# A change to a kernel

A Trainium2 kernel in Tile for eight cores. Each change is traced through the code before it is run; then its result is given, and at the end why.

## The inputs

From the reference program:

~~~python
D_MODEL = 1024
BATCH = 1
SEQ = 256
DEPTH = 2
N_MIXERS = 2
N_CONV_LAYERS = (DEPTH + 1) // 2
N_POOL_LAYERS = DEPTH // 2
CONV_WIDTH = 3
POOL_WINDOWS = (2, 4, 8, 16)
N_POOL_GROUPS = len(POOL_WINDOWS)
POOL_GROUP_W = D_MODEL // N_POOL_GROUPS
N_KEYS = 128
N_EXPERTS = N_KEYS * N_KEYS
PEER_HEADS = 8
PEER_TOPK = 16
D_QUERY = 256
D_HALF = D_QUERY // 2
TOK_CHUNK = 128
N_MOD = 6
EPS = 1e-6
kernel_name = "hybrid_shortconv_pool_peer_adaln"
_drawn_inputs = setup_float32
def setup_float32(seed: int = 0) -> dict:
    key = jax.random.key(0)
    ks = jax.random.split(key, 20)
    D = D_MODEL
    nrm = lambda k, shape, s: jax.random.normal(k, shape, jnp.float32) * s
    inv = D ** -0.5
    return {
        "x": nrm(ks[0], (BATCH, SEQ, D), 1.0),
        "c": nrm(ks[1], (BATCH, D), 1.0),
        "norm1_g": 1.0 + nrm(ks[2], (DEPTH, D), 0.05),
        "norm2_g": 1.0 + nrm(ks[3], (DEPTH, D), 0.05),
        "w_mod": nrm(ks[4], (DEPTH, D, N_MOD * D), 0.5 * inv),
        "b_mod": nrm(ks[5], (DEPTH, N_MOD * D), 0.02),
        "conv_w_in": nrm(ks[6], (N_CONV_LAYERS, D, 3 * D), inv),
        "conv_w": nrm(ks[7], (N_CONV_LAYERS, CONV_WIDTH, D), CONV_WIDTH ** -0.5),
        "conv_w_out": nrm(ks[8], (N_CONV_LAYERS, D, D), inv),
        "pool_w_in": nrm(ks[9], (N_POOL_LAYERS, D, D), inv),
        "pool_w_grp": nrm(ks[10], (N_POOL_LAYERS, N_POOL_GROUPS, POOL_GROUP_W, POOL_GROUP_W), POOL_GROUP_W ** -0.5),
        "pool_scale": 1.0 + nrm(ks[11], (N_POOL_LAYERS, D), 0.1),
        "pool_w_out": nrm(ks[12], (N_POOL_LAYERS, D, D), inv),
        "peer_w_q": nrm(ks[13], (DEPTH, D, PEER_HEADS * D_QUERY), inv),
        "peer_k1": nrm(ks[14], (DEPTH, N_KEYS, D_HALF), D_HALF ** -0.5),
        "peer_k2": nrm(ks[15], (DEPTH, N_KEYS, D_HALF), D_HALF ** -0.5),
        "peer_u": nrm(ks[16], (DEPTH, N_EXPERTS, D), inv),
        "peer_v": nrm(ks[17], (DEPTH, N_EXPERTS, D), 0.5),
        "final_g": 1.0 + nrm(ks[18], (D,), 0.05),
    }
def setup_float32(seed=0):
    import zlib
    import numpy as np
    out = dict(_drawn_inputs(seed))
    spreads = {}
    factors = {}
    for name, (base, spread) in spreads.items():
        noise = np.random.default_rng([zlib.crc32(name.encode()), seed]).standard_normal(out[name].shape)
        drawn = base * np.exp(spread * noise) if base else spread * noise
        out[name] = __import__('jax').numpy.asarray(drawn.astype(out[name].dtype))
    for name, factor in factors.items():
        out[name] = (out[name] * factor).astype(out[name].dtype)
    return out
def setup_inputs():
    return {k: jnp.asarray(v).astype(jnp.bfloat16) for k, v in setup_float32(0).items()}
~~~

## The kernel

This version passes the check below. Lines that stand in the diff are not repeated here, as marked.

~~~python
import contextlib
import numpy as np
import concourse.bass as bass
from concourse import mybir
BF = mybir.dt.bfloat16
F32 = mybir.dt.float32
I32 = mybir.dt.int32
ACT = mybir.ActivationFunctionType
OP = mybir.AluOpType
AX = mybir.AxisListType
ENG = mybir.EngineType
GROUPS = [list(range(8))]
ALL = ("core_a", "core_b", "hbm")
EPS = 1e-6
WINDOWS = (2, 4, 8, 16)
IN_FLIGHT = 4
BLOCKS = ((0, 2, 16), (2, 8, 5), (8, 16, 1))
NCAND = sum((hi - lo) * n for lo, hi, n in BLOCKS)
def input_shard_spec():
    return {
        "conv_w": (None, None, ALL),
        "conv_w_out": (None, None, ALL),
        "pool_w_in": (None, None, ALL),
        "pool_w_out": (None, None, ALL),
        "peer_w_q": (None, None, ALL),
        "peer_u": (None, ALL, None),
        "peer_v": (None, ALL, None),
    }
def kernel(tc, ins, outs):
    nc = tc.nc
    out = outs[0]
    pid = nc.sync.partition_id()
    cnt = np.zeros((8, 128, 260), np.float32)
    for r in range(8):
        g = r // 2
        cnt[r, :, 0:256] = 1.0 / np.minimum(np.arange(256) + 1, WINDOWS[g])
        for s in range(4):
            cnt[r, :, 256 + s] = 1.0 if s <= g else 0.0
    cnt_dram = nc.inline_tensor(cnt, name="pool_cnt")
    with contextlib.ExitStack() as es:
        W = es.enter_context(tc.sbuf_pool(name="w", bufs=1))
        PU = es.enter_context(tc.psum_pool(name="pu", bufs=2))
# ... lines 43 to 49 stand in the diff
        def dep(a, b):
            tc.add_manual_dep(a.ins, b.ins.name, mybir.DependencyInfo(mybir.DependencyClass.Sync, mybir.DependencyReason.DATA), reason="throttle")
        def load(dst, src, after=None):
            i = nc.sync.dma_start(out=dst, in_=src)
            if len(loads) >= IN_FLIGHT:
                dep(i, loads[-IN_FLIGHT])
            if after is not None:
# ... lines 57 to 62 stand in the diff
        xin = T([128, 2, 1024], BF, "xin", tag="grecv0")
        x_src = ins["x"][0, :, :].rearrange("(i p) d -> p i d", p=128)
        wm_src = [ins["w_mod"][l, :, :].rearrange("(k p) n -> p k n", p=128) for l in range(2)]
        wma = T([128, 8, 256], BF, "wma", tag="wp")
# ... lines 67 to 73 stand in the diff
        nc.scalar.dma_start(out=rowb[32:40, :], in_=ins["final_g"][:].rearrange("(k p) -> k p", p=128))
        nc.scalar.dma_start(out=rowb[40:48, :], in_=ins["pool_scale"][:, :].rearrange("o (k p) -> (o k) p", p=128))
        nc.scalar.dma_start(out=rowb[48:51, :], in_=ins["conv_w"][0, :, :])
        ident = T([128, 128], BF, "ident")
        nc.gpsimd.memset(ident[:], 1.0)
        nc.gpsimd.affine_select(out=ident[:], in_=ident[:], compare_op=OP.is_equal, fill=0.0, base=0,
                                pattern=[[-1, 128]], channel_multiplier=1)
        ones = T([128, 128], BF, "ones")
        nc.vector.memset(ones[:], 1.0)
        iota_r = T([128, 128, 8], BF, "iota_r")
        nc.gpsimd.iota(iota_r[:], pattern=[[1, 128], [0, 8]], base=0, channel_multiplier=0, allow_small_or_imprecise_dtypes=True)
        idx_n = T([128, 2, 128], I32, "idx_n")
        nc.gpsimd.iota(idx_n[:], pattern=[[0, 2], [1, 128]], base=0, channel_multiplier=0)
        idx_c = T([128, NCAND], I32, "idx_c")
        off = 0
        for lo, hi, n in BLOCKS:
            m = (hi - lo) * n
            nc.gpsimd.iota(idx_c[:, off:off + m].rearrange("p (a b) -> p a b", b=n), pattern=[[16, hi - lo], [1, n]], base=16 * lo, channel_multiplier=0)
            off += m
        iota16 = T([128, 16], I32, "iota16")
        nc.gpsimd.iota(iota16[:], pattern=[[1, 16]], base=0, channel_multiplier=0)
        def gather(every, mine, pattern="R p f -> S p R f"):
            with tc.collective(replica_groups=GROUPS, shared_outs=[every[:]], sems=1) as cc:
                (recv,) = cc.sems
                inc = cc.remote_dma_broadcast_einops(every[:], mine[:], remote_sem=recv, repeat=pattern)
                cc.wait_inc(recv, inc, acquire=[every[:]])
        def alltoall(dst, src, pattern="R p S f -> S p R f"):
            with tc.collective(replica_groups=GROUPS, shared_outs=[dst[:]], sems=1) as cc:
                (recv,) = cc.sems
                inc = cc.remote_dma_broadcast_einops(dst[:], src[:], remote_sem=recv, rearrange=pattern)
                cc.wait_inc(recv, inc, acquire=[dst[:]])
        def rsqrt(dst, src, name):
            n = src.shape[-1]
            ms = T([128, n], F32, f"ms_{name}", tag=f"ms{n}")
            t = T([128, n], F32, f"nt_{name}", tag=f"nt{n}")
            nc.vector.tensor_scalar(ms[:], src, 1.0 / 1024, EPS, op0=OP.mult, op1=OP.add)
            yi = dst.bitcast(I32)
            nc.vector.tensor_scalar(yi, ms[:].bitcast(I32), 1, 0x7fffffff, op0=OP.logical_shift_right, op1=OP.bitwise_xor)
            nc.vector.tensor_scalar(yi, yi, 0x5f3759df - 0x7fffffff, None, op0=OP.add)
            for _ in range(2):
                nc.vector.tensor_tensor(t[:], dst, dst, OP.mult)
                nc.vector.scalar_tensor_tensor(t[:], t[:], -0.5, ms[:], op0=OP.mult, op1=OP.mult)
                nc.vector.scalar_tensor_tensor(dst, t[:], 1.5, dst, op0=OP.add, op1=OP.mult)
        pca = PS.tile([128, 104], BF, name="pca", tag="s")
        nc.tensor.transpose(pca[:], rowa[:], ident[0:104, 0:104])
        ca = T([128, 104], F32, "ca")
        nc.vector.tensor_copy(ca[:], pca[:])
        th = T([128, 8], F32, "th")
        nc.scalar.activation(th[:], ca[:, 96:104], ACT.Tanh, scale=0.5)
        nc.vector.tensor_scalar(th[:], th[:], 0.5, 0.5, op0=OP.mult, op1=OP.add)
        cact = T([128, 8], BF, "cact")
        nc.vector.tensor_tensor(cact[:], th[:], ca[:, 96:104], OP.mult)
        def gemv(wm, n, name):
            ps = PS.tile([128, n], F32, name="pmod", tag="s")
            for j in range(n):
# ... lines 129 to 138 stand in the diff
        rst = T([128, 2], F32, "rst")
        nc.scalar.activation(junk[:, 0, :], xin[:, 0, :], ACT.Square, accum_out=ssum[:, 0:1])
        nc.vector.scalar_tensor_tensor(junk[:, 1, :], xin[:, 1, :], 1.0, xin[:, 1, :], op0=OP.mult, op1=OP.mult, accum_out=ssum[:, 1:2])
# ... lines 142 to 152 stand in the diff
        load(xown_in[:], ins["x"][0, bass.ds(pid * 32, 32), :])
# ... lines 154 to 166 stand in the diff
        scale_col(A0[:], ma[:, 8:16], 0)
        h0 = T([128, 8, 256], BF, "h0", tag="grecv1")
        for q in range(2):
            pt = PT.tile([128, 4, 256], BF, name="pt", tag="pt")
            for k in range(4):
                for i in range(2):
                    nc.tensor.transpose(pt[:, k, i * 128:(i + 1) * 128], xn[:, i, (4 * q + k) * 128:(4 * q + k + 1) * 128], ident[:])
            for k in range(4):
                kk = 4 * q + k
                if k % 2 == 0:
                    nc.vector.tensor_scalar(h0[:, kk, :], pt[:, k, :], A0[:, kk:kk + 1], ma[:, kk:kk + 1], op0=OP.mult, op1=OP.add)
                else:
                    nc.scalar.activation(h0[:, kk, :], pt[:, k, :], ACT.Identity, scale=A0[:, kk:kk + 1], bias=ma[:, kk:kk + 1])
        pb = PU.tile([128, 256], F32, name="pb", tag="u")
        pcu = PU.tile([128, 2, 256], F32, name="pcu", tag="u")
        for q, dst in ((1, pcu[:, 0, :]), (2, pcu[:, 1, :]), (0, pb[:])):
            for k in range(8):
                nc.tensor.matmul(dst, cwin[:, q, k, :], h0[:, k, :], start=k == 0, stop=k == 7)
        cg = T([128, 256], F32, "cg", tag="f0")
        nc.scalar.copy(cg[:], pcu[:, 0, :])
        v = T([128, 272], F32, "v", tag="f1")
        nc.vector.memset(v[:, 0:2], 0.0)
        nc.vector.tensor_tensor(v[:, 2:258], cg[:], pcu[:, 1, :], OP.mult)
        cv = T([128, 272], F32, "cv", tag="f2")
        nc.vector.tensor_scalar(cv[:, 0:256], v[:, 0:256], cb[:, 48:49], None, op0=OP.mult)
        nc.vector.scalar_tensor_tensor(cv[:, 0:256], v[:, 1:257], cb[:, 49:50], cv[:, 0:256], op0=OP.mult, op1=OP.add)
        nc.vector.scalar_tensor_tensor(cv[:, 0:256], v[:, 2:258], cb[:, 50:51], cv[:, 0:256], op0=OP.mult, op1=OP.add)
        gs = T([128, 256], BF, "gs")
        nc.vector.tensor_tensor(gs[:], cv[:, 0:256], pb[:], OP.mult)
        ga = T([128, 8, 256], BF, "ga", tag="gsend1")
        gather(ga, gs)
        px = PS.tile([128, 8, 32], BF, name="px", tag="s")
        for k in range(8):
# ... lines 200 to 206 stand in the diff
            n = x.shape[-1]
# ... lines 208 to 214 stand in the diff
            ys = T([128, 8, 32], BF, f"ys{l}", tag="ys")
# ... lines 216 to 221 stand in the diff
            nc.gpsimd.tensor_tensor(xa[:], xr[:], bc(a, 32), OP.mult)
            sq = T([128, 8, 32], BF, "sq")
            nc.scalar.activation(sq[:], xr[:], ACT.Square)
            ps = PS.tile([128, 32], F32, name="pn", tag="s")
            for k in range(8):
                nc.tensor.matmul(ps[:], ones[:], sq[:, k, :], start=k == 0, stop=k == 7)
            r = T([128, 32], F32, "rstd")
            rsqrt(r[:], ps[:], "n")
            rb = r[:].unsqueeze(1).to_broadcast([128, 8, 32])
            if b is None:
                nc.vector.tensor_tensor(dst, xa[:], rb, OP.mult)
            else:
                nc.vector.tensor_tensor(xa[:], xa[:], rb, OP.mult)
                nc.vector.tensor_tensor(dst, xa[:], bc(b, 32), OP.add)
        mb = T([128, 32], F32, "mb")
# ... lines 237 to 469 stand in the diff
        wins = [T([128, 272], F32, f"win{s}", tag=f"f{s % 2}") for s in range(2)]
        up = T([128, 272], F32, "up", tag="f2")
        for t in (up, *wins):
            nc.gpsimd.memset(t[:, 0:16], 0.0)
        nc.vector.tensor_copy(up[:, 16:272], pup[:])
        src = up
        for s in range(4):
            dst = wins[s % 2]
            n = 1 << s
            nc.vector.scalar_tensor_tensor(dst[:, 16:272], src[:, 16 - n:272 - n], cnt_sb[:, 256 + s:257 + s], src[:, 16:272], op0=OP.mult, op1=OP.add)
            src = dst
        nc.vector.tensor_tensor(src[:, 16:272], src[:, 16:272], cnt_sb[:, 0:256], OP.mult)
        pooled = T([128, 256], BF, "pooled", tag="gs")
# ... lines 483 to 490 stand in the diff
        for k in range(8):
            j, b = k // 2, k % 2
            nc.tensor.transpose(pf[32 * j:32 * j + 32, b * 128:(b + 1) * 128], fin[:, k, :], ident[:])
        fo = T([128, 256], BF, "fo", tag="gs")
        nc.vector.tensor_copy(fo[:], pf[:])
        fall = T([128, 8, 256], BF, "fall", tag="hT")
        gather(fall, fo)
        for j in range(4):
            eng = nc.sync if j % 2 == 0 else nc.scalar
            eng.dma_start(out=out[0, :, j * 256:(j + 1) * 256].rearrange("(r t) f -> t r f", r=8), in_=fall[32 * j:32 * j + 32])
~~~

## The check

Each version is built for the chip and then run in the instruction-level simulator with its race detector on. The run must end, and the outputs must be finite and agree with the reference within bounds. A version can fail by a data race, a semaphore race, a deadlock, NaN or inf, wrong values, a read of memory that it has not written, or a refusal by the build. The simulator fills memory that was never written with NaN and refuses most reads of bytes that still belong to an earlier tile. Tile gives a tile its slot at its first write; tiles of one tag take their slots in the order in which the code first writes them, while other ready work may be reordered; a deadlock over slots is found when the kernel is built. The race detector takes semaphore waits and drains, with what follows from them, as order. Queue order serves between TensorE's matmuls and transposes, except in the row-tile case below; on another engine it does not order a compute instruction's write after an earlier compute instruction's read, whatever the distance. It also counts as data races, when nothing orders them, two engines on one PSUM bank and 32-partition quadrant, reads included; two matmuls from different row tiles of one tiling mode into one bank and quadrant; and two Pool instructions in which different Q7 cores both read or both write the same 16 partitions, the cores being counted from each operand's start partition. A wait on an engine's compute instruction covers its earlier compute instructions. Most reads of SBUF or PSUM bytes last written under another tensor's name are refused, padding included.

## Change 1, to the kernel above

~~~diff
--- before.py
+++ after.py
@@ -43,7 +43,7 @@
         PT = es.enter_context(tc.psum_pool(name="pt", bufs=2))
         PV = es.enter_context(tc.psum_pool(name="pv", bufs=2))
         PS = es.enter_context(tc.psum_pool(name="ps", bufs=2))
-        es.enter_context(tc.manual_schedule(engines={ENG.SP}))
+        es.enter_context(tc.manual_schedule())
         def T(shape, dt, name, tag=None, bufs=1):
             return W.tile(shape, dt, name=name, tag=tag or name, bufs=bufs)
         loads = []
@@ -57,6 +57,9 @@
                 dep(i, after)
             loads.append(i)
             return i
+        warm = T([128, 1], F32, "warm")
+        nc.vector.memset(warm[:], 0.0)
+        nc.scalar.activation(warm[:], warm[:], ACT.Gelu)
         rowa = T([104, 128], BF, "rowa")
         nc.scalar.dma_start(out=rowa[96:104, :], in_=ins["c"][:, :].rearrange("o (k p) -> (o k) p", p=128))
         nc.scalar.dma_start(out=rowa[0:96, :], in_=ins["b_mod"][:, :].rearrange("l (k p) -> (l k) p", p=128))
@@ -67,7 +70,7 @@
         load(xin[:, 0, :], x_src[:, 0, :])
         load(xin[:, 1, :], x_src[:, 1, :])
         for k in range(0, 8, 4):
-            load(wma[:, k:k + 4, :], wm_src[0][:, k:k + 4, bass.ds(pid * 256, 256)])
+            wma_in = load(wma[:, k:k + 4, :], wm_src[0][:, k:k + 4, bass.ds(pid * 256, 256)])
         rowb = T([51, 128], BF, "rowb")
         nc.scalar.dma_start(out=rowb[0:16, :], in_=ins["norm1_g"][:, :].rearrange("l (k p) -> (l k) p", p=128))
         nc.scalar.dma_start(out=rowb[16:32, :], in_=ins["norm2_g"][:, :].rearrange("l (k p) -> (l k) p", p=128))
@@ -129,10 +132,10 @@
                 for k in range(8):
                     nc.tensor.matmul(ps[:, j:j + 1], wm[:, k, j * 128:(j + 1) * 128], cact[:, k:k + 1], start=k == 0, stop=k == 7)
             mine = T([128, n], F32, f"mm_{name}")
-            i = nc.vector.tensor_copy(mine[:], ps[:])
+            nc.vector.tensor_copy(mine[:], ps[:])
             every = T([128, 8, n], F32, f"me_{name}")
             gather(every, mine)
-            return every, i
+            return every
         ssum = T([128, 2], F32, "ssum")
         xn = T([128, 2, 1024], BF, "xn", tag="gsend0")
         junk = T([128, 2, 1024], BF, "junk", tag="hT")
@@ -142,11 +145,11 @@
         rsqrt(rst[:], ssum[:], "x")
         nc.scalar.activation(xn[:, 0, :], xin[:, 0, :], ACT.Copy, scale=rst[:, 0:1])
         nc.vector.tensor_scalar(xn[:, 1, :], xin[:, 1, :], rst[:, 1:2], None, op0=OP.mult)
-        mod0a, gate0 = gemv(wma, 2, "0a")
+        mod0a = gemv(wma, 2, "0a")
         cwin = T([128, 3, 8, 128], BF, "cwin", tag="act")
         cw_src = ins["conv_w_in"][0, :, :].rearrange("(k p) n -> p k n", p=128)
         for n, q in enumerate((1, 2, 0)):
-            load(cwin[:, q, :, :], cw_src[:, :, bass.ds(pid * 128 + 1024 * q, 128)], after=gate0 if n == 1 else None)
+            load(cwin[:, q, :, :], cw_src[:, :, bass.ds(pid * 128 + 1024 * q, 128)], after=wma_in if n == 1 else None)
         cwo = T([128, 8, 128], BF, "cwo", tag="pwo")
         load(cwo[:], ins["conv_w_out"][0, :, :].rearrange("(k p) n -> p k n", p=128))
         xown_in = T([32, 1024], BF, "xown_in", tag="po0")
@@ -154,13 +157,48 @@
         wmb = T([128, 8, 512], BF, "wmb", tag="wm")
         for k in range(0, 8, 4):
             load(wmb[:, k:k + 4, :], wm_src[0][:, k:k + 4, bass.ds(pid * 512 + 2048, 512)])
+        def load_q(l):
+            wq = T([128, 8, 256], BF, f"wq{l}", tag="wq")
+            kin = T([128, 2, 128], BF, f"kin{l}", tag="kin")
+            src = ins["peer_w_q"][l, :, :].rearrange("(k p) n -> p k n", p=128)
+            for k in range(0, 8, 4):
+                load(wq[:, k:k + 4, :], src[:, k:k + 4, :])
+            load(kin[:, 0, :], ins["peer_k1"][l, :, :])
+            load(kin[:, 1, :], ins["peer_k2"][l, :, :])
+            return wq, kin
+        uT = [T([128, 16, 8, 128], BF, f"uT{l}") for l in range(2)]
+        vv = [None, None]
+        un = [[], []]
+        def load_u(l, n):
+            un[l].append(T([128, 1024], BF, "un", bufs=3))
+            load(un[l][n][:], ins["peer_u"][l, n * 128:(n + 1) * 128, :])
+        def load_v(l, n):
+            if n == 0:
+                vv[l] = T([128, 16, 1024], BF, f"vv{l}", tag="vv")
+            load(vv[l][:, n, :], ins["peer_v"][l, n * 128:(n + 1) * 128, :])
+        def flip(l, n, eng="act"):
+            pt = PT.tile([128, 8, 128], BF, name="pt", tag="pt")
+            for k in range(8):
+                nc.tensor.transpose(pt[:, k, :], un[l][n][:, k * 128:(k + 1) * 128], ident[:])
+            if eng == "act":
+                nc.scalar.copy(uT[l][:, n], pt[:])
+            else:
+                nc.vector.tensor_copy(uT[l][:, n], pt[:])
+        q0 = load_q(0)
+        for n in range(6):
+            load_u(0, n)
+        for n in range(6, 16):
+            load_u(0, n)
+            load_v(0, n - 6)
+        for n in range(10, 16):
+            load_v(0, n)
+        def scale_col(dst, m, g0):
+            nc.vector.tensor_scalar(dst, m, 1.0, None, op0=OP.add)
+            nc.vector.tensor_tensor(dst, dst, cb[:, g0:g0 + 8], OP.mult)
         pcb = PS.tile([128, 51], BF, name="pcb", tag="s")
         nc.tensor.transpose(pcb[:], rowb[:], ident[0:51, 0:51])
         cb = T([128, 51], F32, "cb")
         nc.vector.tensor_copy(cb[:], pcb[:])
-        def scale_col(dst, m, g0):
-            nc.vector.tensor_scalar(dst, m, 1.0, None, op0=OP.add)
-            nc.vector.tensor_tensor(dst, dst, cb[:, g0:g0 + 8], OP.mult)
         ma = T([128, 16], F32, "ma")
         nc.vector.tensor_tensor(ma[:], mod0a[:].rearrange("p r j -> p (r j)"), ca[:, 0:16], OP.add)
         A0 = T([128, 8], F32, "A0")
@@ -200,7 +238,7 @@
             nc.tensor.transpose(px[:, k, :], xown_in[:, k * 128:(k + 1) * 128], ident[0:32, 0:32])
         xr = T([128, 8, 32], F32, "xr")
         nc.scalar.copy(xr[:], px[:])
-        mod0b, _ = gemv(wmb, 4, "0b")
+        mod0b = gemv(wmb, 4, "0b")
         def bc(col, n):
             return col.unsqueeze(2).to_broadcast([128, 8, n])
         def add_gated(y, gate, x):
@@ -208,7 +246,7 @@
             tmp = T([128, 8, n], F32, "addg", tag=f"addg{n}")
             nc.vector.tensor_tensor(tmp[:], y, bc(gate, n), OP.mult)
             nc.vector.tensor_tensor(x, x, tmp[:], OP.add)
-        def columns_out(w, a, gate, l):
+        def columns_out(w, a, gate, l, fill=None):
             py = PU.tile([128, 256], F32, name="py", tag="u")
             for k in range(8):
                 nc.tensor.matmul(py[:], w[:, k, :], a[:, k, :], start=k == 0, stop=k == 7)
@@ -216,6 +254,8 @@
             nc.vector.tensor_copy(ys[:], py[:].rearrange("p (r t) -> p r t", r=8))
             yr = T([128, 8, 32], BF, f"yr{l}", tag="yr")
             alltoall(yr, ys)
+            if fill:
+                fill()
             add_gated(yr[:], gate, xr[:])
         def normed(dst, a, b):
             xa = T([128, 8, 32], F32, "xa")
@@ -237,233 +277,266 @@
         nc.vector.tensor_tensor(mb[:], mod0b[:].rearrange("p r j -> p (r j)"), ca[:, 16:48], OP.add)
         A02 = T([128, 8], F32, "A02")
         scale_col(A02[:], mb[:, 16:24], 16)
-        columns_out(cwo, ga, mb[:, 0:8], 0)
-        def fold_keys(l):
-            wq = T([128, 8, 256], BF, f"wq{l}", tag="wq")
-            kin = T([128, 2, 128], BF, f"kin{l}", tag="kin")
-            src = ins["peer_w_q"][l, :, :].rearrange("(k p) n -> p k n", p=128)
-            for k in range(0, 8, 4):
-                load(wq[:, k:k + 4, :], src[:, k:k + 4, :])
-            load(kin[:, 0, :], ins["peer_k1"][l, :, :])
-            load(kin[:, 1, :], ins["peer_k2"][l, :, :])
-            pk = PT.tile([128, 2, 128], BF, name="pk", tag="pt")
+        def fold_keys(l, wq, kin):
+            pk = PS.tile([128, 2, 128], BF, name="pk", tag="s")
             for s in range(2):
                 nc.tensor.transpose(pk[:, s, :], kin[:, s, :], ident[:])
             kT = T([128, 2, 128], BF, f"kT{l}", tag="kT")
             nc.scalar.copy(kT[:], pk[:])
             wp = T([128, 8, 2, 128], BF, f"wp{l}", tag="wp")
+            wqT = []
             for s in range(2):
-                wqT = T([128, 8, 128], BF, f"wqT{l}{s}", tag="wqT")
+                wqT.append(T([128, 8, 128], BF, f"wqT{l}{s}", tag=("po0", "grecv1")[s]))
                 pq = PT.tile([128, 8, 128], BF, name="pq", tag="pt")
                 for k in range(8):
                     nc.tensor.transpose(pq[:, k, :], wq[:, k, s * 128:(s + 1) * 128], ident[:])
-                nc.scalar.copy(wqT[:], pq[:])
+                nc.scalar.copy(wqT[s][:], pq[:])
+                yield wp
+            for s in range(2):
                 for h in range(2):
                     pw = PT.tile([128, 4, 128], F32, name="pw", tag="pt")
                     for k in range(4):
-                        nc.tensor.matmul(pw[:, k, :], wqT[:, 4 * h + k, :], kT[:, s, :], start=True, stop=True)
+                        nc.tensor.matmul(pw[:, k, :], wqT[s][:, 4 * h + k, :], kT[:, s, :], start=True, stop=True)
                     nc.scalar.copy(wp[:, 4 * h:4 * h + 4, s, :], pw[:])
-            return wp
-        uT = [None, None]
-        vv = [None, None]
-        def load_u(l):
-            uT[l] = T([128, 16, 8, 128], BF, f"uT{l}")
-            src = ins["peer_u"][l, :, :].rearrange("(n p) d -> p n d", p=128)
-            for n in range(16):
-                un = T([128, 1024], BF, "un", bufs=3)
-                load(un[:], src[:, n, :])
-                pt = PT.tile([128, 8, 128], BF, name="pt", tag="pt")
+                yield wp
+        class Half:
+            def __init__(self, l, i):
+                self.l, self.i = l, i
+            def R(self, shape, dt, name):
+                return T(shape, dt, f"{name}{self.l}{self.i}", tag=f"{name}{self.i}")
+            def scores(self, hT, wp):
+                self.ps = PS.tile([128, 2, 128], F32, name="sc", tag="s")
                 for k in range(8):
-                    nc.tensor.transpose(pt[:, k, :], un[:, k * 128:(k + 1) * 128], ident[:])
-                if l == 0 and n % 2 == 1:
-                    nc.vector.tensor_copy(uT[l][:, n], pt[:])
-                else:
-                    nc.scalar.copy(uT[l][:, n], pt[:])
-        def load_v(l):
-            vv[l] = T([128, 16, 1024], BF, f"vv{l}", tag="vv")
-            src = ins["peer_v"][l, :, :].rearrange("(n p) d -> p n d", p=128)
-            for n in range(16):
-                load(vv[l][:, n, :], src[:, n, :])
-        def topk(hT, wp, l, i):
-            def R(shape, dt, name):
-                return T(shape, dt, f"{name}{l}{i}", tag=f"{name}{i}")
-            ps = PS.tile([128, 2, 128], F32, name="sc", tag="s")
-            for k in range(8):
-                nc.tensor.matmul(ps[:], hT[:].rearrange("p r (j i) k -> p i (r j) k", i=2)[:, i, :, k], wp[:, k], start=k == 0, stop=k == 7)
-            sp = R([128, 2, 128], I32, "sp")
-            nc.vector.scalar_tensor_tensor(sp[:], ps[:].bitcast(I32), -128, idx_n[:], op0=OP.bitwise_and, op1=OP.bitwise_or)
-            spf = sp[:].bitcast(F32)
-            v16 = R([128, 2, 16], F32, "v16")
-            tmp = R([128, 2, 128], F32, "tmp")
-            for s in range(2):
-                nc.vector.max(v16[:, s, 0:8], spf[:, s, :])
-            for s in range(2):
-                nc.vector.match_replace(tmp[:, s, :], v16[:, s, 0:8], spf[:, s, :], -3.0e38)
-            for s in range(2):
-                nc.vector.max(v16[:, s, 8:16], tmp[:, s, :])
-            cand = R([128, NCAND], F32, "cand")
-            off = 0
-            for lo, hi, n in BLOCKS:
-                m = (hi - lo) * n
-                nc.vector.tensor_tensor(cand[:, off:off + m].rearrange("p (a b) -> p a b", b=n),
-                                        v16[:, 0, lo:hi].unsqueeze(2).to_broadcast([128, hi - lo, n]),
-                                        v16[:, 1, 0:n].unsqueeze(1).to_broadcast([128, hi - lo, n]), OP.add)
-                off += m
-            cp = R([128, NCAND], I32, "cp")
-            nc.vector.scalar_tensor_tensor(cp[:], cand[:].bitcast(I32), -256, idx_c[:], op0=OP.bitwise_and, op1=OP.bitwise_or)
-            cpf = cp[:].bitcast(F32)
-            s16 = R([128, 16], F32, "s16")
-            ctmp = R([128, NCAND], F32, "ctmp")
-            nc.vector.max(s16[:, 0:8], cpf)
-            nc.vector.match_replace(ctmp[:], s16[:, 0:8], cpf, -3.0e38)
-            nc.vector.max(s16[:, 8:16], ctmp[:])
-            dd = R([128, 16], F32, "dd")
-            nc.vector.tensor_scalar(dd[:], s16[:], s16[:, 0:1], 0.5, op0=OP.subtract, op1=OP.mult)
-            tt = R([128, 16], F32, "tt")
-            nc.scalar.activation(tt[:], dd[:], ACT.Tanh)
-            ab = R([128, 2, 16], I32, "ab")
-            nc.vector.tensor_scalar(ab[:, 0, :], s16[:].bitcast(I32), 255, 4, op0=OP.bitwise_and, op1=OP.logical_shift_right)
-            nc.vector.tensor_scalar(ab[:, 1, :], s16[:].bitcast(I32), 15, None, op0=OP.bitwise_and)
-            ii = R([128, 2, 16], I32, "ii")
-            nc.vector.tensor_scalar(ii[:], v16[:].bitcast(I32), 127, None, op0=OP.bitwise_and)
-            idx = R([128, 2, 16], BF, "idx")
-            nc.vector.tensor_copy(idx[:], ii[:])
-            oh = R([128, 2, 16, 16], BF, "oh")
-            for s in range(2):
-                nc.vector.tensor_tensor(oh[:, s], ab[:, s, :].unsqueeze(2).to_broadcast([128, 16, 16]), iota16[:].unsqueeze(1).to_broadcast([128, 16, 16]), OP.is_equal)
-                nc.vector.tensor_tensor(oh[:, s], oh[:, s], idx[:, s, :].unsqueeze(1).to_broadcast([128, 16, 16]), OP.mult)
-            pk = R([128, 16, 3], BF, "pk")
-            den = R([128, 16], F32, "den")
-            nc.vector.tensor_scalar(den[:], tt[:], -1.0, 1.0, op0=OP.mult, op1=OP.add)
-            nc.vector.reciprocal(den[:], den[:])
-            with nc.allow_low_precision("indices up to 127 are exact in bf16"):
-                nc.vector.tensor_reduce(pk[:].rearrange("p k q -> p q k")[:, 0:2, :], oh[:], AX.X, OP.add)
-            ex = R([128, 16], F32, "ex")
-            zz = R([128, 1], F32, "zz")
-            nc.vector.scalar_tensor_tensor(ex[:], tt[:], 1.0, den[:], op0=OP.add, op1=OP.mult, accum_out=zz[:])
-            nc.vector.reciprocal(zz[:], zz[:])
-            nc.vector.tensor_scalar(pk[:, :, 2], ex[:], zz[:, 0:1], None, op0=OP.mult)
-            tk = R([16, 8, 16, 3], BF, "tk")
-            with tc.collective(replica_groups=GROUPS, shared_outs=[tk[:]], sems=1) as cc:
-                (recv,) = cc.sems
-                inc = cc.remote_dma_broadcast_einops(tk[:], pk[:], remote_sem=recv, rearrange="R (S j) k q -> S j R k q")
-                cc.wait_inc(recv, inc, acquire=[tk[:]])
-            return tk
-        def gates(tk, l, i):
-            pl = PS.tile([128, 3, 16], F32, name="pl", tag="s")
-            for q in range(3):
-                nc.tensor.matmul(pl[:, q, :], tk[:, :, :, q].rearrange("j h k -> j (h k)"), ident[0:16, 0:16], start=True, stop=True)
-            sel = T([128, 3, 16], BF, "sel", tag=f"sel{i}")
-            nc.vector.tensor_copy(sel[:], pl[:])
-            gsend = T([128, 8, 16, 16], BF, "gsend", tag=f"gsend{i}")
-            for j0 in range(0, 16, 8):
+                    nc.tensor.matmul(self.ps[:], hT[:].rearrange("p r (j i) k -> p i (r j) k", i=2)[:, self.i, :, k], wp[:, k], start=k == 0, stop=k == 7)
+            def top_keys(self):
+                R = self.R
+                sp = R([128, 2, 128], I32, "sp")
+                nc.vector.scalar_tensor_tensor(sp[:], self.ps[:].bitcast(I32), -128, idx_n[:], op0=OP.bitwise_and, op1=OP.bitwise_or)
+                spf = sp[:].bitcast(F32)
+                v16 = self.v16 = R([128, 2, 16], F32, "v16")
+                tmp = R([128, 2, 128], F32, "tmp")
+                for s in range(2):
+                    nc.vector.max(v16[:, s, 0:8], spf[:, s, :])
+                for s in range(2):
+                    nc.vector.match_replace(tmp[:, s, :], v16[:, s, 0:8], spf[:, s, :], -3.0e38)
+                for s in range(2):
+                    nc.vector.max(v16[:, s, 8:16], tmp[:, s, :])
+            def top_pairs(self):
+                R, v16 = self.R, self.v16
+                cand = R([128, NCAND], F32, "cand")
+                off = 0
+                for lo, hi, n in BLOCKS:
+                    m = (hi - lo) * n
+                    nc.vector.tensor_tensor(cand[:, off:off + m].rearrange("p (a b) -> p a b", b=n),
+                                            v16[:, 0, lo:hi].unsqueeze(2).to_broadcast([128, hi - lo, n]),
+                                            v16[:, 1, 0:n].unsqueeze(1).to_broadcast([128, hi - lo, n]), OP.add)
+                    off += m
+                cp = R([128, NCAND], I32, "cp")
+                nc.vector.scalar_tensor_tensor(cp[:], cand[:].bitcast(I32), -256, idx_c[:], op0=OP.bitwise_and, op1=OP.bitwise_or)
+                cpf = cp[:].bitcast(F32)
+                s16 = self.s16 = R([128, 16], F32, "s16")
+                ctmp = R([128, NCAND], F32, "ctmp")
+                nc.vector.max(s16[:, 0:8], cpf)
+                nc.vector.match_replace(ctmp[:], s16[:, 0:8], cpf, -3.0e38)
+                ii = R([128, 2, 16], I32, "ii")
+                nc.vector.tensor_scalar(ii[:], v16[:].bitcast(I32), 127, None, op0=OP.bitwise_and)
+                nc.vector.max(s16[:, 8:16], ctmp[:])
+                self.idx = R([128, 2, 16], BF, "idx")
+                nc.vector.tensor_copy(self.idx[:], ii[:])
+                dd = R([128, 16], F32, "dd")
+                nc.vector.tensor_scalar(dd[:], s16[:], s16[:, 0:1], 0.5, op0=OP.subtract, op1=OP.mult)
+                self.tt = R([128, 16], F32, "tt")
+                nc.scalar.activation(self.tt[:], dd[:], ACT.Tanh)
+            def choices(self):
+                R, s16, tt = self.R, self.s16, self.tt
+                ab = R([128, 2, 16], I32, "ab")
+                nc.vector.tensor_scalar(ab[:, 0, :], s16[:].bitcast(I32), 255, 4, op0=OP.bitwise_and, op1=OP.logical_shift_right)
+                nc.vector.tensor_scalar(ab[:, 1, :], s16[:].bitcast(I32), 15, None, op0=OP.bitwise_and)
+                oh = R([128, 2, 16, 16], BF, "oh")
+                for s in range(2):
+                    nc.vector.tensor_tensor(oh[:, s], ab[:, s, :].unsqueeze(2).to_broadcast([128, 16, 16]), iota16[:].unsqueeze(1).to_broadcast([128, 16, 16]), OP.is_equal)
+                den = R([128, 16], F32, "den")
+                nc.vector.tensor_scalar(den[:], tt[:], -1.0, 1.0, op0=OP.mult, op1=OP.add)
+                for s in range(2):
+                    nc.vector.tensor_tensor(oh[:, s], oh[:, s], self.idx[:, s, :].unsqueeze(1).to_broadcast([128, 16, 16]), OP.mult)
+                nc.vector.reciprocal(den[:], den[:])
+                pk = R([128, 16, 3], BF, "pk")
+                with nc.allow_low_precision("indices up to 127 are exact in bf16"):
+                    nc.vector.tensor_reduce(pk[:].rearrange("p k q -> p q k")[:, 0:2, :], oh[:], AX.X, OP.add)
+                ex = R([128, 16], F32, "ex")
+                zz = R([128, 1], F32, "zz")
+                nc.vector.scalar_tensor_tensor(ex[:], tt[:], 1.0, den[:], op0=OP.add, op1=OP.mult, accum_out=zz[:])
+                nc.vector.reciprocal(zz[:], zz[:])
+                nc.vector.tensor_scalar(pk[:, :, 2], ex[:], zz[:, 0:1], None, op0=OP.mult)
+                self.tk = R([16, 8, 16, 3], BF, "tk")
+                with tc.collective(replica_groups=GROUPS, shared_outs=[self.tk[:]], sems=1) as cc:
+                    (recv,) = cc.sems
+                    inc = cc.remote_dma_broadcast_einops(self.tk[:], pk[:], remote_sem=recv, rearrange="R (S j) k q -> S j R k q")
+                    cc.wait_inc(recv, inc, acquire=[self.tk[:]])
+            def listed(self):
+                pl = PS.tile([128, 3, 16], F32, name="pl", tag="s")
+                for q in range(3):
+                    nc.tensor.matmul(pl[:, q, :], self.tk[:, :, :, q].rearrange("j h k -> j (h k)"), ident[0:16, 0:16], start=True, stop=True)
+                self.sel = T([128, 3, 16], BF, "sel", tag=f"sel{self.i}")
+                nc.vector.tensor_copy(self.sel[:], pl[:])
+                self.gsend = T([128, 8, 16, 16], BF, "gsend", tag=f"gsend{self.i}")
+            def one_hots(self, c):
                 def cols8(q):
-                    return sel[:, q, j0:j0 + 8].unsqueeze(1).to_broadcast([128, 128, 8])
+                    return self.sel[:, q, 8 * c:8 * c + 8].unsqueeze(1).to_broadcast([128, 128, 8])
                 oa = T([128, 128, 8], BF, "oa", bufs=2)
                 ob = T([128, 128, 8], BF, "ob", bufs=2)
                 nc.vector.tensor_tensor(oa[:], iota_r[:], cols8(0), OP.is_equal)
+                nc.vector.tensor_tensor(ob[:], iota_r[:], cols8(1), OP.is_equal)
                 nc.vector.tensor_tensor(oa[:], oa[:], cols8(2), OP.mult)
-                nc.vector.tensor_tensor(ob[:], iota_r[:], cols8(1), OP.is_equal)
+                self.oab = oa, ob
+            def gates(self, c):
+                oa, ob = self.oab
                 for q in range(2):
                     pg = PT.tile([128, 4, 128], F32, name="pg", tag="pt")
                     for j in range(4):
                         nc.tensor.matmul(pg[:, j, :], ob[:, :, 4 * q + j], oa[:, :, 4 * q + j], start=True, stop=True)
-                    jj = j0 + 4 * q
-                    nc.scalar.copy(gsend[:, :, :, jj:jj + 4], pg[:].rearrange("p j (s e) -> p s e j", s=8))
-            grecv = T([128, 8, 16, 16], BF, f"grecv{l}{i}", tag=f"grecv{i}")
-            alltoall(grecv, gsend, "R p S e j -> S p R e j")
-            return grecv
-        def experts_out(act, grecv, l, i):
-            a = T([128, 16, 8, 16], BF, f"am{l}{i}", tag=f"gsend{i}")
-            av = act[:].rearrange("p e i (r j) -> p e i r j", r=8)[:, :, i]
-            gv = grecv[:].rearrange("p r e j -> p e r j")
-            for e in range(0, 16, 4):
-                nc.vector.tensor_tensor(a[:, e:e + 4], av[:, e:e + 4], gv[:, e:e + 4], OP.mult)
-            po = T([128, 8, 8, 16], BF, f"po{l}{i}", tag=f"po{i}")
-            for dh in range(2):
-                pv = PV.tile([128, 4, 8, 16], F32, name="pv", tag="pv")
-                for d in range(4):
-                    dd = 4 * dh + d
-                    for e in range(16):
-                        nc.tensor.matmul(pv[:, d], vv[l][:, e, dd * 128:(dd + 1) * 128], a[:, e], start=e == 0, stop=e == 15)
-                nc.scalar.copy(po[:, :, 4 * dh:4 * dh + 4, :], pv[:].rearrange("p d r j -> p r d j"))
-            rv = T([128, 8, 8, 16], BF, f"rv{l}{i}", tag=f"rv{i}")
-            alltoall(rv, po, "R p S k t -> S p R k t")
-            return rv
-        def collect(rv, gate, i):
-            pr = PS.tile([128, 8, 16], F32, name="pr", tag="s")
-            for r in range(8):
-                nc.tensor.matmul(pr[:], ident[:], rv[:, r], start=r == 0, stop=r == 7)
-            add_gated(pr[:], gate, xr[:].rearrange("p k (j i) -> p i k j", i=2)[:, i])
-        def peer(l, wp, a2, b2, g2, filler):
+                    jj = 8 * c + 4 * q
+                    nc.scalar.copy(self.gsend[:, :, :, jj:jj + 4], pg[:].rearrange("p j (s e) -> p s e j", s=8))
+                if c == 1:
+                    self.grecv = T([128, 8, 16, 16], BF, f"grecv{self.l}{self.i}", tag=f"grecv{self.i}")
+                    alltoall(self.grecv, self.gsend, "R p S e j -> S p R e j")
+            def gated(self, act):
+                self.a = T([128, 16, 8, 16], BF, f"am{self.l}{self.i}", tag=f"gsend{self.i}")
+                av = act[:].rearrange("p e i (r j) -> p e i r j", r=8)[:, :, self.i]
+                gv = self.grecv[:].rearrange("p r e j -> p e r j")
+                for e in range(0, 16, 4):
+                    nc.vector.tensor_tensor(self.a[:, e:e + 4], av[:, e:e + 4], gv[:, e:e + 4], OP.mult)
+                self.po = T([128, 8, 8, 16], BF, f"po{self.l}{self.i}", tag=f"po{self.i}")
+            def values(self, d):
+                l, i = self.l, self.i
+                if d % 4 == 0:
+                    self.pv = PV.tile([128, 4, 8, 16], F32, name="pv", tag="pv")
+                for e in range(16):
+                    nc.tensor.matmul(self.pv[:, d % 4], vv[l][:, e, d * 128:(d + 1) * 128], self.a[:, e], start=e == 0, stop=e == 15)
+                if d % 4 == 3:
+                    nc.scalar.copy(self.po[:, :, d - 3:d + 1, :], self.pv[:].rearrange("p d r j -> p r d j"))
+                if d == 7:
+                    self.rv = T([128, 8, 8, 16], BF, f"rv{l}{i}", tag=f"rv{i}")
+                    alltoall(self.rv, self.po, "R p S k t -> S p R k t")
+            def collect(self, gate):
+                pr = PS.tile([128, 8, 16], F32, name="pr", tag="s")
+                for r in range(8):
+                    nc.tensor.matmul(pr[:], ident[:], self.rv[:, r], start=r == 0, stop=r == 7)
+                add_gated(pr[:], gate, xr[:].rearrange("p k (j i) -> p i k j", i=2)[:, self.i])
+        def peer(l, wp, a2, b2, g2, flips, places, in_values, tail, before):
             hm = T([128, 32, 8], BF, f"hm{l}", tag="hm")
             normed(hm[:].rearrange("p t k -> p k t"), a2, b2)
             hT = T([128, 8, 32, 8], BF, f"hT{l}", tag="hT")
             gather(hT, hm, "R p t k -> S p R t k")
-            tk = [topk(hT, wp, l, i) for i in range(2)]
+            for f in before:
+                f()
+            h = [Half(l, i) for i in range(2)]
+            for i in range(2):
+                h[i].scores(hT, wp)
             act = T([128, 16, 2, 128], BF, f"act{l}", tag="act")
             hv = hT[:].rearrange("p r (j i) k -> p i (r j) k", i=2)
-            for e in range(0, 16, 2):
-                pu = PU.tile([128, 2, 256], F32, name="pu", tag="u")
-                for m in range(2):
-                    for k in range(8):
-                        nc.tensor.matmul(pu[:, m, :], uT[l][:, e + m, k, :], hv[:, :, :, k], start=k == 0, stop=k == 7)
-                nc.scalar.activation(act[:, e:e + 2].rearrange("p e i t -> p e (i t)"), pu[:], ACT.Gelu)
-            gr = [gates(tk[i], l, i) for i in range(2)]
-            filler()
-            rv = []
-            for i in range(2):
-                rv.append(experts_out(act, gr[i], l, i))
-            for i in range(2):
-                collect(rv[i], g2, i)
-        wp0 = fold_keys(0)
-        load_u(0)
-        load_v(0)
+            steps = [
+                h[0].top_keys, h[0].top_pairs, h[0].choices, h[1].top_keys,
+                h[0].listed, lambda: h[0].one_hots(0), lambda: h[0].gates(0), lambda: h[0].one_hots(1), lambda: h[0].gates(1),
+                h[1].top_pairs, h[1].choices, lambda: h[0].gated(act),
+                h[1].listed, lambda: h[1].one_hots(0), lambda: h[1].gates(0), lambda: h[1].one_hots(1), lambda: h[1].gates(1),
+            ]
+            pu = None
+            n = 0
+            for e in range(16):
+                if e in flips:
+                    for x in flips[e]:
+                        flip(l, x)
+                if e % 2 == 0:
+                    pu = PU.tile([128, 2, 256], F32, name="pu", tag="u")
+                for k in range(8):
+                    nc.tensor.matmul(pu[:, e % 2, :], uT[l][:, e, k, :], hv[:, :, :, k], start=k == 0, stop=k == 7)
+                if e % 2 == 1:
+                    nc.scalar.activation(act[:, e - 1:e + 1].rearrange("p e i t -> p e (i t)"), pu[:], ACT.Gelu)
+                while n < len(steps) and n < len(places) and places[n] <= e:
+                    steps[n]()
+                    n += 1
+            for d in range(8):
+                while n < len(steps) and places[n] <= 16 + d:
+                    steps[n]()
+                    n += 1
+                h[0].values(d)
+            h[1].gated(act)
+            for d in range(8):
+                h[1].values(d)
+                if d == 3:
+                    h[0].collect(g2)
+                if d in in_values:
+                    in_values[d]()
+            if tail:
+                tail()
+            h[1].collect(g2)
         later = {}
-        def layer1_early():
-            wm1 = T([128, 8, 768], BF, "wm1", tag="wm")
+        def layer1_loads():
+            wm1 = later["wm1"] = T([128, 8, 768], BF, "wm1", tag="wm")
             for k in range(0, 8, 2):
                 load(wm1[:, k:k + 2, :], wm_src[1][:, k:k + 2, bass.ds(pid * 768, 768)])
-            grp = T([128, 4, 2, 256], BF, "grp", tag="wqT")
+            grp = later["grp"] = T([128, 4, 2, 256], BF, "grp")
             load(grp[:], ins["pool_w_grp"][0, :, :, :].rearrange("g (i p) o -> p g i o", p=128))
-            pwo = T([128, 8, 128], BF, "pwo")
+            pwo = later["pwo"] = T([128, 8, 128], BF, "pwo")
             load(pwo[:], ins["pool_w_out"][0, :, :].rearrange("(k p) n -> p k n", p=128))
-            pwi = T([128, 8, 128], BF, "pwi")
+            pwi = later["pwi"] = T([128, 8, 128], BF, "pwi")
             load(pwi[:], ins["pool_w_in"][0, :, :].rearrange("(k p) n -> p k n", p=128))
-            cnt_sb = T([128, 260], F32, "cnt_sb")
+            cnt_sb = later["cnt"] = T([128, 260], F32, "cnt_sb")
             load(cnt_sb[:], cnt_dram[bass.ds(pid, 1), :, :].rearrange("o p n -> (o p) n"))
+            later["q1"] = load_q(1)
+            for n in range(16):
+                load_u(1, n)
+        def layer1_mods():
+            every = gemv(later["wm1"], 6, "1")
+            m1 = later["m1"] = T([128, 48], F32, "m1")
+            nc.vector.tensor_tensor(m1[:], every[:].rearrange("p r j -> p (r j)"), ca[:, 48:96], OP.add)
+            A1 = later["A1"] = T([128, 2, 8], F32, "A1")
+            scale_col(A1[:, 0, :], m1[:, 8:16], 8)
+            scale_col(A1[:, 1, :], m1[:, 32:40], 24)
+        def layer1_fold():
+            pwo, grp = later["pwo"], later["grp"]
             for k in range(8):
-                nc.gpsimd.tensor_scalar(pwo[:, k, :], pwo[:, k, :], cb[:, 40 + k:41 + k], None, op0=OP.mult)
-            mcol = T([128, 8, 128], BF, "mcol")
+                nc.scalar.activation(pwo[:, k, :], pwo[:, k, :], ACT.Copy, scale=cb[:, 40 + k:41 + k])
+            mcol = later["mcol"] = T([128, 8, 128], BF, "mcol")
+            gT = T([128, 8, 2, 128], BF, "gT", tag="grecv0")
+            for hh in range(2):
+                pg = PT.tile([128, 8, 128], BF, name="pgt", tag="pt")
+                for x in range(8):
+                    gi, o = 4 * hh + x // 2, x % 2
+                    nc.tensor.transpose(pg[:, x, :], grp[:, gi // 2, gi % 2, o * 128:(o + 1) * 128], ident[:])
+                nc.scalar.copy(gT[:, 4 * hh:4 * hh + 4].rearrange("p a o n -> p (a o) n"), pg[:])
             for hh in range(2):
                 pm = PT.tile([128, 4, 128], F32, name="pm", tag="pt")
-                for g2 in range(2):
-                    g = 2 * hh + g2
-                    for i in range(2):
-                        pg = PS.tile([128, 2, 128], BF, name="pgt", tag="s")
-                        for o in range(2):
-                            nc.tensor.transpose(pg[:, o, :], grp[:, g, i, o * 128:(o + 1) * 128], ident[:])
-                        gT = T([128, 2, 128], BF, "gT", bufs=2)
-                        nc.scalar.copy(gT[:], pg[:])
-                        for o in range(2):
-                            nc.tensor.matmul(pm[:, 2 * g2 + i, :], gT[:, o, :], pwo[:, 2 * g + o, :], start=o == 0, stop=o == 1)
+                for x in range(4):
+                    gi = 4 * hh + x
+                    for o in range(2):
+                        nc.tensor.matmul(pm[:, x, :], gT[:, gi, o, :], pwo[:, 2 * (gi // 2) + o, :], start=o == 0, stop=o == 1)
                 nc.scalar.copy(mcol[:, 4 * hh:4 * hh + 4, :], pm[:])
-            every, _ = gemv(wm1, 6, "1")
-            m1 = T([128, 48], F32, "m1")
-            nc.vector.tensor_tensor(m1[:], every[:].rearrange("p r j -> p (r j)"), ca[:, 48:96], OP.add)
-            A1 = T([128, 2, 8], F32, "A1")
-            scale_col(A1[:, 0, :], m1[:, 8:16], 8)
-            scale_col(A1[:, 1, :], m1[:, 32:40], 24)
-            later.update(pwi=pwi, cnt=cnt_sb, mcol=mcol, m1=m1, A1=A1)
-            later["wp1"] = fold_keys(1)
-            load_u(1)
-        peer(0, wp0, A02[:], mb[:, 8:16], mb[:, 24:32], layer1_early)
-        load_v(1)
+        def layer1_keys():
+            for wp in fold_keys(1, *later["q1"]):
+                later["wp1"] = wp
+        def conv_fill():
+            for x in fold_keys(0, *q0):
+                later["wp0"] = x
+            flip(0, 0)
+            flip(0, 1)
+        columns_out(cwo, ga, mb[:, 0:8], 0, fill=conv_fill)
+        layer1_loads()
+        peer(0, later["wp0"], A02[:], mb[:, 8:16], mb[:, 24:32],
+             flips={e: [e + 4] for e in range(0, 12)},
+             places=[0, 0, 1, 2, 6, 6, 8, 8, 10, 10, 11, 12, 14, 14, 15, 16, 17],
+             in_values={1: layer1_mods, 5: layer1_fold}, tail=layer1_keys,
+             before=[lambda: flip(0, 2), lambda: flip(0, 3)])
+        for n in range(16):
+            load_v(1, n)
         m1, A1, cnt_sb = later["m1"], later["A1"], later["cnt"]
         h1 = T([128, 32, 8], BF, "h1", tag="hm")
         normed(h1[:].rearrange("p t k -> p k t"), A1[:, 0, :], m1[:, 0:8])
         hA = T([128, 8, 32, 8], BF, "hA", tag="hT")
         gather(hA, h1, "R p t k -> S p R t k")
+        for n in range(0, 4):
+            flip(1, n)
         pup = PU.tile([128, 256], F32, name="pup", tag="u")
         for k in range(8):
             nc.tensor.matmul(pup[:], later["pwi"][:, k, :], hA[:, :, :, k], start=k == 0, stop=k == 7)
@@ -483,8 +556,13 @@
         nc.vector.tensor_tensor(pooled[:], src[:, 16:272], up[:, 16:272], OP.subtract)
         pa = T([128, 8, 256], BF, "pa", tag="gsend1")
         gather(pa, pooled)
-        columns_out(later["mcol"], pa, m1[:, 16:24], 1)
-        peer(1, later["wp1"], A1[:, 1, :], m1[:, 24:32], m1[:, 40:48], lambda: None)
+        for n in range(4, 8):
+            flip(1, n)
+        columns_out(later["mcol"], pa, m1[:, 16:24], 1, fill=lambda: [flip(1, n) for n in (8, 9)])
+        peer(1, later["wp1"], A1[:, 1, :], m1[:, 24:32], m1[:, 40:48],
+             flips={e: [e + 12] for e in range(0, 4)},
+             places=[0, 0, 1, 4, 6, 6, 9, 9, 11, 11, 13, 15, 17, 17, 19, 19, 21],
+             in_values={}, tail=None, before=[lambda: flip(1, 10), lambda: flip(1, 11)])
         fin = T([128, 8, 32], BF, "fin")
         normed(fin[:], cb[:, 32:40], None)
         pf = PS.tile([128, 256], BF, name="pf", tag="s")
~~~

### Trace

1. Hunks in order.
- `manual_schedule()` now covers every engine.
- `warm` is a new [128,1] tile, with a memset and a Gelu.
- `wma_in` replaces `gate0` as the throttle, and `gemv` returns one value.
- `load_q`, `load_u`, `load_v` and `flip` are defined early. The layer 0 loads go on SP early (tags `wq`, `kin`, `un` with 3 slots, `vv`), and `scale_col` moves up.
- `columns_out` gains `fill`.
- `fold_keys` becomes a generator, with `wqT` on tags `po0` and `grecv1` and `pk` on PSUM tag `s`.
- `topk`, `gates` and the rest become class `Half`, placed by `steps` and `places`.
- The layer 1 work is split into loads, mods, fold and keys. `pwo` scaling moves to ScalarE, and `gT` goes to `grecv0`.
- Both `peer` calls get flips and places.

2. `warm`: VectorE writes it and ScalarE reads and rewrites it, all under one name. A [128,1] Gelu is legal. Closed by `nc.vector.memset(warm[:], 0.0)`.

3. Throttle: `wma_in` is the second trip's DMA (k = 4), issued before the `cwin` loads on SP. The dependency points backwards, so it makes no cycle.

4. Can the early `un` loads stall SP for ever?
- `un` has 3 slots, so load 3 waits for flip(0,0) and SP stops there.
- flip(0,0) runs in `conv_fill`, after `columns_out`'s exchange. Its inputs `cwo`, `xown_in`, `wmb`, `wq` and `kin` were all loaded before `un` 3.
- Load 15 waits for flip(0,12), which `flips={e: [e + 4]...}` puts at e = 8. Before that, flips 0 and 1 are in `conv_fill`, 2 and 3 in `before`, and 4 to 11 at e = 0 to 7.
- The expert rows are reached in order, and uT[0][:, e] is flipped before trip e: row 0 in `conv_fill`, row 4 at e = 0, row 15 at e = 11.
- `wm1` follows on SP and is needed only in `in_values` 1. Nothing earlier waits for it, so no cycle is found.

5. Layer 1 on SP:
- `un`(1,0) waits for flip(0,13) at e = 9, and `un`(1,3) waits for flip(1,0) after `gather(hA, ...)`.
- `un`(1,15) waits for flip(1,12), at e = 0 of the second `peer`.
- The `vv1` loads come behind it, and `values` of layer 1 starts only after e = 15.
- No value matmul precedes flip 12, so this closes.

6. Reused slots:
- `po0` carries `xown_in`, `wqT00`, `po00`, `wqT10`, `po10`. Each is last read before the next first write: `px`, `pw`, the exchange at d = 7, then the tail.
- `grecv1` carries `h0`, `wqT01`, `grecv01`, `wqT11`, `grecv11`. `h[1].gated(act)` reads `grecv01` before the tail writes `wqT11`.
- `grecv0` gives `gT` its slot at `in_values` 5, after `h[0].gated`.
- Remote writes into `grecv` are declared by `shared_outs`.

7. PSUM:
- The two `sc` tiles fill both `s` slots. `h[1].top_keys` at place 2 frees the second, before `pl` at place 6.
- `pg`, `pt` and `pw` are one bank each (4·128·4 or 8·128·2 = 2048 bytes).
- `pv` takes two tiles per half, freed by a ScalarE copy at d = 3 and d = 7.
- No slot cycle appears.

8. `pwo` scaling on ScalarE uses `scale=cb[:, 40 + k:41 + k]`, a [128,1] fp32 pointer in SBUF, which is legal. `cb` is written before any call of it. `scale_col` refers to `cb` only when called, after `cb = T(...)`.

9. Are the `places` consistent with the data? In `peer` 0 the list is 0,0,1,2,6,6,8,8,10,10,11,12,14,14,15,16,17, which is 17 entries for 17 steps.
- Step 4 is `listed` at 6, after `choices` at 1.
- Steps 5 to 8 are one-hots and gates at 6, 8, 8, 10.
- Steps 9 and 10 are `h[1].top_pairs` and `choices` at 10 and 11.
- Step 11 is `lambda: h[0].gated(act)`, with `places[11]` = 12.

10. What has `act` received at e = 12?
- The writer is `nc.scalar.activation(act[:, e - 1:e + 1]...)`, under `if e % 2 == 1`.
- Trip 1 writes rows 0 and 1, trip 7 writes 6 and 7, and trip 11 writes 10 and 11. Trip 12 opens a new `pu` and writes nothing to `act`.
- The `while` of trip 12 then calls step 11, with `n` = 11 and `places[11] <= 12`.
- `gated` loops `for e in range(0, 16, 4)` and multiplies `av[:, e:e + 4]`. Its pieces are rows 0-3, 4-7, 8-11 and 12-15.
- The first three are written. Rows 12 and 13 are written only in trip 13 and rows 14 and 15 in trip 15, both later in the code.

11. Could dependency tracking still delay the fourth multiply until those Gelus? Dependencies follow the recorded accesses in code order. The Gelus of trips 13 and 15 come after the multiply, so they become writes after a read and wait for it. With VectorE in written order the multiply certainly precedes them.

12. What lies in those bytes? `act` holds 16·2·128·2 = 8192 bytes per partition, and rows 12 to 15 are bytes 6144 to 8191. The printed earlier user of tag `act` is `cwin`, 3·8·128·2 = 6144 bytes, so it ends exactly where row 12 begins. No printed line has written that part of the slot; the simulator holds NaN there. The read is of never-written memory, and its products would feed `self.a`, then the `pv` matmuls.

13. `peer` 1: `places[11]` = 15, and the Gelu of trip 15 stands before the `while` in that trip, so `gated` there follows all sixteen rows. The same holds for `h[1].gated(act)`, which stands after the e loop. Only layer 0, half 0 is early.

14. Weighing: the SP stalls, reused tags and PSUM slots close without a cycle. The early `h[0].gated(act)` is certain on every schedule, because its fourth multiply reads act[:, 12:16] before any writer in code order. The forecast is a refused read of unwritten memory; the lesser alternative is that the same read is reported as NaN further on.

Verdict before the run: it reads memory that it has not written, or goes out of bounds (chance of passing: 4 in 100).

### Result

The version read memory that it had not written, or went out of bounds.

~~~text
concourse.bass_interp.WorkerFailure: Worker process crashed during simulation: 2 (exit code 1), 3 (exit code 1), 4 (exit code 1), 5 (exit code 1), 6 (exit code 1), 7 (exit code 1), 8 (exit code 1)
Worker 2 raised RuntimeError: Attempt to read data for sbuf tensor act0_614 (id: 104) accessed memory that's uninitialized
(The other workers' errors are in this exception's `raised`, and on stderr.)
~~~

## Trying a fix

Steps 10 and 12 found it. Worker 2's `act0_614` is layer 0's `act`, whose rows 12 to 15 `gated` reads at `places[11]` = 12, before trips 13 and 15 write them. Its place must be 15; `peer` 1 already has that.

~~~diff
--- before.py
+++ after.py
@@ -526,5 +526,5 @@
         peer(0, later["wp0"], A02[:], mb[:, 8:16], mb[:, 24:32],
              flips={e: [e + 4] for e in range(0, 12)},
-             places=[0, 0, 1, 2, 6, 6, 8, 8, 10, 10, 11, 12, 14, 14, 15, 16, 17],
+             places=[0, 0, 1, 2, 6, 6, 8, 8, 10, 10, 11, 15, 15, 15, 15, 16, 17],
              in_values={1: layer1_mods, 5: layer1_fold}, tail=layer1_keys,
              before=[lambda: flip(0, 2), lambda: flip(0, 3)])
~~~

In trip 15 the last Gelu stands before the `while`, so all sixteen rows precede `gated`. The list keeps 17 ascending entries; `h[1].listed` and `one_hots(0)` move from trip 14 to 15, in unchanged step order and still before `h[0].values(0)`. No tile or byte is added, and the slot order is kept. The remaining risk is a later fault that the crash hid, in the layer 1 stages or reused tags; steps 4 to 7 found none. Chance of passing: 87 in 100.

The patched version passed the check.

The pass confirms that `places[11]` = 15 cures the fault; it was not run on a chip. The move gives up an overlap: the first three multiplies read rows 0 to 11, complete after trip 11, yet now stand in trip 15. The layer 1 call, already at 15, needs no mending.

## Why change 1 failed

The deciding rule, that memory must be written before it is read, comes from the check and the message. In the version before the change, `experts_out` ran after the whole Gelu loop, so every row of `act` was written before its multiplies.

A chip would be harmed too (not run): the multiply would take whatever lay there, and `values` would sum it.

The trace in hindsight. The forecast was right, by the true cause. Step 10 decided it, with the count of rows that Gelu has written by trip 12. Step 12 adds the byte count against `cwin`, which recounts correctly and fits the refusal. Step 13 holds too: the layer 1 entry, 15, follows the last Gelu.

The result settles step 14's doubt between a refused read and NaN further on: the read itself was refused. The findings of steps 4 to 7, that no SP stall, reused tag or PSUM slot stops the run, are borne out by the patched version, which changes no load, flip, tag or pool size.

To carry over. When a consumer that reads a whole tile is moved into the loop that fills it, count which rows the producer has written by the trip where it is placed, including a producer that writes only every second trip.
